# A change to a kernel

A Trainium2 kernel in Tile. Each change is traced through the code before it is run; then its result is given, and at the end why.

## The inputs

From the reference program:

~~~python
D_MODEL = 2048
BATCH = 1
SEQ = 128
DEPTH = 4
DEC_BATCH = 1
DEC_SEQ = 256
PAST_LEN = 128
GRID_W = 64
N_MIXERS = 3
HEAD_DIM = 128
EPS = 1e-6
NEG_INF = -1e30
ROPE_THETA = 10000.0
WIN_HEADS = D_MODEL // HEAD_DIM
WIN_KV_HEADS = WIN_HEADS // 4
WIN_WIDTH = WIN_HEADS * HEAD_DIM
WIN_KV_WIDTH = WIN_KV_HEADS * HEAD_DIM
WINDOW = 128
BLOCK = 128
NAT_HEADS = D_MODEL // HEAD_DIM
NAT_WIDTH = NAT_HEADS * HEAD_DIM
NAT_ROWS = 8
NAT_COLS = 16
NAT_QCOLS = 16
NAT_KCOLS = NAT_QCOLS + NAT_COLS
GMLP_WIDTH = 2 * D_MODEL
GMLP_GROUPS = 16
CHUNK = 128
kernel_name = 'hybrid_diffusion_prefix_step'
_drawn_inputs = setup_inputs
def setup_inputs(seed: int = 0) -> dict:
    key = jax.random.key(seed)
    ks = iter(jax.random.split(key, 32))
    nrm = lambda shape: jax.random.normal(next(ks), shape, jnp.float32)
    n_win, n_nat, n_gm = _n_of_kind(0), _n_of_kind(1), _n_of_kind(2)
    d = D_MODEL
    return {
        'x_prompt': nrm((BATCH, SEQ, d)),
        'x_sample': nrm((DEC_BATCH, DEC_SEQ, d)),
        'cache_win_k': nrm((DEC_BATCH, n_win, PAST_LEN, WIN_KV_HEADS, HEAD_DIM)),
        'cache_win_v': nrm((DEC_BATCH, n_win, PAST_LEN, WIN_KV_HEADS, HEAD_DIM)),
        'cache_nat_k': nrm((DEC_BATCH, n_nat, PAST_LEN, NAT_HEADS, HEAD_DIM)),
        'cache_nat_v': nrm((DEC_BATCH, n_nat, PAST_LEN, NAT_HEADS, HEAD_DIM)),
        'c': nrm((DEC_BATCH, d)),
        'c_ctx': nrm((d,)),
        'norm_g': 1.0 + 0.02 * nrm((DEPTH, d)),
        'w_ada': nrm((DEPTH, d, 3 * d)) * (0.2 * d ** -0.5),
        'b_ada': 0.02 * nrm((DEPTH, 3 * d)),
        'win_w_in': nrm((n_win, d, 2 * WIN_WIDTH + 2 * WIN_KV_WIDTH)) * d ** -0.5,
        'win_q_norm': 1.0 + 0.02 * nrm((n_win, HEAD_DIM)),
        'win_k_norm': 1.0 + 0.02 * nrm((n_win, HEAD_DIM)),
        'win_sink': nrm((n_win, WIN_HEADS)),
        'win_w_out': nrm((n_win, WIN_WIDTH, d)) * WIN_WIDTH ** -0.5,
        'nat_w_in': nrm((n_nat, d, 4 * NAT_WIDTH)) * d ** -0.5,
        'nat_q_norm': 1.0 + 0.02 * nrm((n_nat, HEAD_DIM)),
        'nat_k_norm': 1.0 + 0.02 * nrm((n_nat, HEAD_DIM)),
        'nat_rel_bias': 0.5 * nrm((n_nat, NAT_HEADS, 2 * NAT_ROWS - 1, 2 * NAT_COLS - 1)),
        'nat_w_out': nrm((n_nat, NAT_WIDTH, d)) * NAT_WIDTH ** -0.5,
        'gmlp_w_in': nrm((n_gm, d, 3 * GMLP_WIDTH)) * d ** -0.5,
        'gmlp_ln_g': 1.0 + 0.02 * nrm((n_gm, GMLP_WIDTH)),
        'gmlp_ln_b': 0.02 * nrm((n_gm, GMLP_WIDTH)),
        'gmlp_w_s': nrm((n_gm, GMLP_GROUPS, CHUNK, CHUNK)) * CHUNK ** -0.5,
        'gmlp_b_s': 1.0 + 0.02 * nrm((n_gm, GMLP_GROUPS, CHUNK)),
        'gmlp_w_out': nrm((n_gm, GMLP_WIDTH, d)) * GMLP_WIDTH ** -0.5,
    }
def setup_inputs(seed=0):
    import zlib
    import numpy as np
    out = dict(_drawn_inputs(seed))
    spreads = {}
    factors = {'cache_win_k': 8.0,
     'cache_win_v': 8.0,
     'cache_nat_k': 8.0,
     'cache_nat_v': 8.0,
     'norm_g': 2.816,
     'win_q_norm': 8.0,
     'win_k_norm': 2.699,
     'win_sink': 64.0,
     'win_w_out': 3.019,
     'nat_q_norm': 8.0,
     'nat_k_norm': 2.992,
     'nat_rel_bias': 8.0,
     'nat_w_out': 4.09,
     'gmlp_ln_g': 8.0,
     'gmlp_ln_b': 8.0,
     'gmlp_b_s': 8.0}
    for name, (base, spread) in spreads.items():
        noise = np.random.default_rng([zlib.crc32(name.encode()), seed]).standard_normal(out[name].shape)
        drawn = base * np.exp(spread * noise) if base else spread * noise
        out[name] = __import__('jax').numpy.asarray(drawn.astype(out[name].dtype))
    for name, factor in factors.items():
        out[name] = (out[name] * factor).astype(out[name].dtype)
    return out
~~~

## The kernel

This version passes the check below. Parts that the changes do not touch are left out, as marked.

~~~python
import heapq
import re
from itertools import chain
import concourse.bass as bass
import concourse.tile as tile
from concourse import mybir
from concourse.masks import make_identity
F32 = mybir.dt.float32
F32R = mybir.dt.float32r
BF16 = mybir.dt.bfloat16
AF = mybir.ActivationFunctionType
ALU = mybir.AluOpType
AX = mybir.AxisListType
P = 128
T = 384
D = 2048
EPS = 1e-6
NEG = -1e30
NR, NH, NL = 4, 3, 3
# ... lines 20 to 32 stand in the diff
    return bass.AP(ap.tensor, ap.offset, a)
class _Eng:
    def __init__(self, rec, name):
        self._r, self._n = rec, name
    def __getattr__(self, op):
        return lambda *a, **k: self._r.add(self._n, op, a, k)
class Rec:
    GRAIN = 8
    OUTS = ("out", "accum_out")
    def __init__(self, nc):
# ... lines 43 to 45 left out
        self.wr, self.rd, self.bank, self.tiles, self.main = {}, {}, {}, {}, None
        self.side, self.chunk = None, []
    @staticmethod
    def span(ap):
        if not hasattr(ap, "tensor"):
            ap = ap[:, :]
        name = re.match(r"[A-Za-z]+\d*", ap.tensor.name).group()
# ... lines 53 to 65 stand in the diff
        for s in ap.shape[1:]:
            n *= s
        return n
    def cost(self, e, op, a, k):
        n = self.cols(a[0] if a else k["out"])
        if e == "tensor":
            if op == "transpose":
                d = 84 if a[0].dtype == F32R else 109
            elif "tile_position" in k:
                d = 135
            elif a[2].dtype == F32R:
# ... lines 77 to 80 left out
        if e == "vector":
# ... lines 82 to 86 left out
            elif op == "scalar_tensor_tensor":
                d = n / 0.96 + (129 if hasattr(k["scalar"], "ap") else 70)
            elif op == "tensor_scalar":
# ... lines 90 to 93 left out
        if e == "scalar":
# ... lines 95 to 97 left out
            d += 95 if "accum_out" in k else 0
# ... lines 99 to 107 left out
    def add(self, e, op, a, k):
        i = len(self.ops)
        w = [k[x] for x in self.OUTS if x in k] + ([a[0]] if a else [])
        r = [v for x, v in k.items() if x not in self.OUTS] + list(a[1:])
# ... lines 112 to 137 stand in the diff
                    for x in self.rd.get((s[0], g), ()):
                        (order if self.ops[x][0] == e else data).add(x)
                if s[0][:2] == "bk" and e == "tensor":
                    x = self.bank.get(s[0])
                    if x is not None:
                        order.add(x)
                    self.bank[s[0]] = i
        if e == "tensor" and any(s and s[0] in ("hH", "hL") for s in r):
            if self.main is not None:
                order.add(self.main)
            self.main = i
            self.side = None
        elif e == "tensor" and (op == "transpose" or a[2].dtype == F32R):
            if self.side is None:
                self.side = i
            elif self.side != i:
                order.add(i - 1)
        else:
            self.side = None
        self.ops.append((e, op, a, k))
# ... lines 158 to 168 stand in the diff
            self.dep, self.dur, self.lat, self.eng, self.load = [], [], [], [], []
        order -= data
        self.dep.append([(x, True) for x in data] + [(x, False) for x in order])
        d, l = self.cost(e, op, a, k)
        self.dur.append(d)
        self.lat.append(l)
        self.eng.append("tensor vector scalar gpsimd sync".split().index(e))
        self.load.append(self.dma_bytes(a) / 395.0 if op == "dma_start" else 0)
    SEM = 45
    def join(self):
        for i, c in enumerate(self.chunk):
            if c != i:
                have = set(x for x, _ in self.dep[c])
# ... lines 182 to 191 left out
    def in_order(self, land=1500):
        n = len(self.ops)
        free, dma = [0.0] * 5, 0.0
        start, done = [0.0] * n, [0.0] * n
        for i in range(n):
# ... lines 197 to 200 left out
            if self.load[i]:
                dma = max(dma, t + 700) + self.load[i]
                done[i] = max(dma + land, t + self.lat[i])
# ... lines 204 to 206 left out
    def due(self, start):
        n = len(self.ops)
        late = [1e12] * n
        for i in range(n - 1, -1, -1):
            if self.eng[i] == 0:
                late[i] = start[i]
            for x, data in self.dep[i]:
                v = late[i] - (self.lat[x] + self.load[x] + self.SEM if data else 0)
                if v < late[x]:
                    late[x] = v
        return late
    MARGIN = 250
    def schedule(self, late, land=4000):
        n = len(self.ops)
        succ, left = [[] for _ in range(n)], [0] * n
        for i in range(n):
            left[i] = len(self.dep[i])
            for x, _ in self.dep[i]:
                succ[x].append(i)
        start, done = [0.0] * n, [0.0] * n
        free, dma = [0.0] * 5, 0.0
        wait, ready = [[] for _ in range(5)], [[] for _ in range(5)]
        key = [(float(i) if self.chunk[i] == i else -1.0) if self.eng[i] == 0 else late[i] for i in range(n)]
# ... lines 230 to 233 left out
        while count < n:
            best, be = None, None
            for e in range(5):
                if ready[e]:
                    t = free[e]
                elif wait[e]:
# ... lines 240 to 242 left out
                if best is None or t < best:
                    best, be = t, e
            e, t = be, best
            while wait[e] and wait[e][0][0] <= t:
# ... lines 247 to 249 left out
            if e in (1, 2) and wait[e]:
                end, hold = t + self.dur[i], None
                for est, j in wait[e]:
                    if est < end and late[j] < end and late[j] < late[i] and (hold is None or est < hold):
                        hold = est
                if hold is not None:
# ... lines 256 to 260 left out
            if self.load[i]:
                dma = max(dma, t + 700) + self.load[i]
                done[i] = max(dma + land, t + self.lat[i])
# ... lines 264 to 281 left out
class Net:
    def __init__(self, tc, pool, psum, dram, a):
        self.tc, self.nc, self.a = tc, Rec(tc.nc), a
        self.pe_t = self.dve_t = self.act_t = self.slot_t = 0.0
        self.lr = {}
        def t(name, cols, dt=F32):
            return pool.tile([P, cols], dt, name=name, tag=name)
        self.pool, self.seq = pool, 0
        self.hH, self.hL = t("hH", 16 * T, F32R), t("hL", 16 * T, F32R)
        self.pm, self.px = list(range(NPAIR)), []
        self.xt = [None] * NXP
# ... lines 293 to 303 stand in the diff
        self.mask = t("mask", 256, F32R)
        self.sel = t("sel", 4)
        self.spad = t("spad", 64)
        self.sT = t("sT", 32)
        self.normg = t("normg", 64)
        self.bada = t("bada", 192)
# ... lines 310 to 323 stand in the diff
        self.xs = dram.tile([P, 16 * T], F32, name="xs", tag="xs")
        self.misc = []
        self.headq, self.heads, self.head_gap = [], [], 99
        self.heads_done = 0
        self.convq, self.conv_limit, self.conv_done, self.burst = [], 0, 0, 1
        self.ada_half, self.ada_wait, self.ada_hold = -1, 0, False
# ... lines 330 to 337 left out
    def dma(self, out, in_):
        self.nc.sync.dma_start(out, in_)
    def _v(self, cost):
        self.dve_t = max(self.dve_t, self.slot_t) + cost
    def mm(self, out, lhsT, rhs, start, stop, **kw):
        self.pe_t += max(self._n(rhs) * (4 if rhs.dtype == F32 else 1), 128) / 2400 + 0.003
# ... lines 344 to 348 left out
    def tr(self, out, in_):
        self.pe_t += 0.084
        self.nc.tensor.transpose(out, in_, self.ident)
    def vtt(self, out, in0, in1, op):
        self._v(self._n(out) / 960 + 0.07)
        self.nc.vector.tensor_tensor(out=out, in0=in0, in1=in1, op=op)
    def vts(self, out, in0, s1, s2, op0, op1=None):
        self._v(self._n(out) / 1920 + 0.13)
        if op1 is None:
# ... lines 358 to 363 left out
    def vttr(self, out, in0, in1, op0, op1, scalar, acc):
        self._v(self._n(out) / 960 + 0.13)
        self.nc.vector.tensor_tensor_reduce(out=out, in0=in0, in1=in1, op0=op0, op1=op1, scale=1.0,
                                            scalar=scalar, accum_out=acc)
# ... lines 368 to 373 left out
    def act(self, out, in_, f=AF.Copy, **kw):
        self.act_t = max(self.act_t, self.slot_t) + self._n(in_) / 1190 + (0.25 if kw else 0.1)
        self.nc.scalar.activation(out, in_, f, **kw)
    def ev(self, out, in_):
        if self.act_t <= self.dve_t:
# ... lines 379 to 381 left out
    def split(self, h, l, src):
        self.act(h, src)
        self.vtt(l, src, h.bitcast(F32), ALU.subtract)
# ... lines 385 to 387 left out
    def new(self, tag, cols, dt=F32):
        self.seq += 1
        return self.pool.tile([P, cols], dt, name=f"{tag}_{self.seq}", tag=tag)
    def palloc(self, pref="m", dt=F32):
        for p in ((self.px, self.pm) if pref == "x" else (self.pm, self.px)):
            if p:
                i = p.pop(0)
                return i, self.new(f"pair{i}", 1536, dt)
        raise RuntimeError("no pair free")
    def prel(self, pr):
        i = pr[0]
        (self.pm if i < NPAIR else self.px).append(i)
    def scratch(self):
        a, b, c, d = (self.new(n, 896) for n in ("Pt", "PH", "PTH", "PLT"))
# ... lines 402 to 407 left out
    def stat(self):
        self.st_i = (self.st_i + 1) % len(self.st)
        return self.st[self.st_i]
    def gbank(self):
# ... lines 412 to 414 left out
        return self.bk[self.gl[self.g_i]]
    def abank(self):
        self.a_i = (self.a_i + 1) % len(self.al)
        return self.bk[self.al[self.a_i]]
    def banks(self, g, a):
        self.gl, self.al, self.g_i, self.a_i = g, a, -1, -1
    def start_stream(self, units):
        self.units = units
        self.idx, cnt = [], {"w": 0, "a": 0}
        for k, _ in units:
            k = "a" if k == "a" else "w"
            self.idx.append(cnt[k])
            cnt[k] += 1
        self.at = {q: [i for i, (k, _) in enumerate(units) if k == q] for q in "war"}
        self.freed, self.a_used = [False] * cnt["w"], 0
        self.at_a, self.a_last = {}, {}
        self.prepped = 0
# ... lines 432 to 440 stand in the diff
        while self.nd <= n and self.nd < len(self.units):
            k, m = self.units[self.nd][0], self.idx[self.nd]
            if k != "a" and m >= NR and not self.freed[m - NR]:
                break
            if k == "a":
# ... lines 446 to 449 left out
                self.at_a[self.nd] = self.new(tag, cols)
            self.dma(self.slot(self.nd), self.units[self.nd][1])
            self.nd += 1
    def prep(self, upto):
        while self.prepped <= upto and self.prepped < len(self.at["w"]):
# ... lines 455 to 461 left out
            self.lr[w] = self.dve_t
# ... lines 463 to 467 left out
    def take(self, pd=PD):
# ... lines 469 to 471 left out
        self.slot_t = self.pe_t
# ... lines 473 to 476 left out
        self.pe_t = max(self.pe_t, self.lr[w])
# ... lines 478 to 494 left out
    def bg(self):
        self.step_r()
        self.step_heads()
# ... lines 498 to 504 stand in the diff
                next(g)
            except StopIteration:
                self.misc.remove(g)
    def spawn(self, g):
# ... lines 509 to 512 left out
        self.misc.append(g)
    def step_heads(self):
# ... lines 515 to 521 left out
        if self.headq and self.head_gap >= HEAD_GAP[self.ada_layer] and self.headq[0][0]():
            g = self.headq.pop(0)[1]()
            next(g)
            self.heads.append(g)
            self.head_gap = 0
    def step_conv(self, burst=0):
        n, burst = 0, burst or self.burst
        while self.convq and n < burst and self.conv_done < self.conv_limit:
# ... lines 530 to 537 left out
    def force(self, what, cond):
        n = 0
        while not cond():
# ... lines 541 to 547 left out
    def dve_chunks(l):
        return 16 - 2 * len(PE_ADA[l]) - (2 * len(MAIN_CP) if l == 1 else 0)
    def ada_plan(self):
        self.aseq = []
        segs = [(0, 2)] + [(l, p) for l in (1, 2, 3) for p in range(3)]
        for s, (l, p) in enumerate(segs):
# ... lines 554 to 568 stand in the diff
        if half != self.ada_half:
            self.ada_half = half
# ... lines 571 to 599 stand in the diff
            self.ada_one()
    def mod(self, l, p, cond, c):
        col = cond * 48 + p * 16 + c
        return self.ada[l % 2][:, col:col + 1]
    def make_A(self, l, c0=0, n=16):
        ada = self.ada[l % 2].rearrange("p (c m) -> p c m", c=2)
        av = self.Av[l % 2].rearrange("p (c m) -> p c m", c=2)
        g = _bcast(self.normg[:, l * 16 + c0:l * 16 + c0 + n], 1, 2)
        self.vstt(av[:, :, c0:c0 + n], ada[:, :, 16 + c0:16 + c0 + n], 1.0, g, ALU.add, ALU.mult)
    def setup(self):
# ... lines 610 to 612 left out
        self.dma(craw, a["cT"])
        for i in range(NXP):
            self.xt[i] = self.new(f"pair{NPAIR + i}", 1536)
            self.dma(self.xt[i], a["xT"][:, i * 1536:(i + 1) * 1536])
# ... lines 617 to 622 left out
        self.vstt(th, th, 1.0, craw, ALU.add, ALU.mult)
        self.vts(self.sT, th, 0.5, None, ALU.mult)
        self.pad_s()
        nc.scalar.dma_start(self.normg, a["normg"])
        nc.scalar.dma_start(self.bada, a["bada"])
# ... lines 628 to 631 left out
    def setup2(self, step):
        crow, rtmp = self.cbc, self.aux
        if step == 0:
            self.dma(crow[0:2, :], self.a["crow"])
            self.dma(self.sink, bass.AP(self.a["sink"].tensor, 0, [[0, P], [1, 32]]))
            self.act(self.identR, self.ident)
        elif step < 3:
            r = crow[0:2, (step - 1) * 1024:step * 1024]
            self.act(rtmp[0:2, :1024], r, AF.Tanh, scale=0.5)
            self.vstt(rtmp[0:2, :1024], rtmp[0:2, :1024], 1.0, r, ALU.add, ALU.mult)
            self.vts(r, rtmp[0:2, :1024], 0.5, None, ALU.mult)
        elif step == 3:
            self.dma(self.srow, crow[0:2, :])
    def ssq(self, b, last):
        if b == 0:
            self.act(self.S, self.xc(b), AF.Square)
        else:
            self.sq = self.sqs[b % 2]
            self.act(self.sq, self.xc(b), AF.Square)
            if not last:
                self.vtt(self.S, self.S, self.sq, ALU.add)
    def rstd1(self, bank):
        st, st2 = self.stat(), self.stat()
        for n, src in enumerate((self.S, self.sq)):
# ... lines 656 to 658 left out
        self.vts(st[:, :3], bank[:, :3], 1.0 / D, EPS, ALU.mult, ALU.add)
        self.pow(st2[:, :3], st[:, :3])
        self.rst = st2
    def rstd2(self, bank):
        for t in range(3):
            d = self.diag[:, t * P:(t + 1) * P]
            self.vts(d, self.ident, self.rst[:, t:t + 1], None, ALU.mult)
# ... lines 666 to 686 left out
        self.ada_hold = True
# ... lines 688 to 744 left out
    def x_load(self, l, b):
        i = NPAIR + b // 4
        if b % 4 == 0:
            self.force("xpair", lambda: i in self.px)
            self.px.remove(i)
            self.xt[b // 4] = self.new(f"pair{i}", 1536)
        src = self.a["xT"] if l == 0 else self.xs
        self.dma(self.xc(b), src[:, b * T:(b + 1) * T])
    def w_out(self, l, parts, pairs):
        last = l == 3
        lag = []
        def store(b):
            self.dma((self.a["y"] if last else self.xs)[:, b * T:(b + 1) * T], self.xc(b))
# ... lines 758 to 764 left out
        banks = self.bk[4:6]
# ... lines 766 to 773 left out
        for p in range(parts):
            self.force("conv", lambda: self.conv_done >= 8 * p + 8)
            self.burst = 1
            if p == parts - 1:
                for i in pairs:
                    self.prel(i)
                assert len(self.pm) == NPAIR, self.pm
                self.scratch()
            for b in range(16):
# ... lines 783 to 788 left out
                for cond, lo, hi in ((0, 0, P), (1, P, T)):
                    xs = self.xc(b)[:, lo:hi]
                    self.vstt(xs, bank[:, lo:hi], self.mod(l, 2, cond, b), xs, ALU.mult, ALU.add)
                if p == parts - 1:
                    lag.append(b)
                if p == parts - 1 and b >= 12:
                    self.ada_hold = True
                if b < 15 or p < parts - 1:
                    self.bg()
                if p == parts - 1 and not last:
                    if b == 14:
                        units(0, CUT[0])
                    for n, cp in enumerate(PE_ADA[l + 1][:-2]):
                        if b == WO_AT[n]:
                            self.pe_ada_mm(self.bk[5])
                        elif b == WO_AT[n] + 1:
                            self.pe_ada_out(l + 1, cp, self.bk[5])
            self.conv_limit = max(self.conv_limit, 8 * p + 24)
        flush()
        if not last:
            units(CUT[0], CUT[1])
            self.rstd1(self.bk[7])
            units(CUT[1], CUT[2])
            self.rstd2(self.bk[6])
            units(CUT[2], 16)
            store(15)
            def outs(c):
                self.pe_ada_out(l + 1, PE_ADA[l + 1][c - 2], banks[c])
                if c == 0:
                    self.act(self.arow, banks[1][:, :256])
# ... lines 819 to 825 stand in the diff
        xv = X.rearrange("p (h a b f) -> p h a b f", h=4, a=2, b=2)
        tv = tmp.rearrange("p (h a b f) -> p h a b f", h=4, a=2, b=2)
        sv = S.rearrange("p (a b f) -> p a b f", a=2, b=2)
        for b in range(2):
            self.vtt(tv[:, :, :, b, :], xv[:, :, :, 1 - b, :], _bcast(sv[:, :, b, :], 1, 4), ALU.mult)
        x3 = X.rearrange("p (h d) -> p h d", h=4)
        self.vtt(x3, x3, _bcast(C, 1, 4), ALU.mult)
        self.vtt(X, X, tmp, ALU.add)
        self.prel(ti)
    def evac3(self, bk3, pr):
        for t in range(3):
            self.act(pr[:, t * 512:(t + 1) * 512], bk3[t])
    def k_gen(self, kind, li, grp, pi):
        pr = pi[1]
        st, st2, st3 = self.stat(), self.stat(), self.stat()
        yield
        self.squares(pr, st, 0, 6)
        yield
        self.squares(pr, st, 6, 12)
        yield
        self.vts(st2, st, 1.0 / P, EPS, ALU.mult, ALU.add)
        self.pow(st3, st2)
        yield
        for t in range(3):
            if t == 0 or kind == "nat":
                for h in range(4):
                    o = slice(t * 512 + h * P, t * 512 + h * P + P)
                    self.vstt(pr[:, o], pr[:, o], st3[:, t * 4 + h:t * 4 + h + 1], self.gk, ALU.mult, ALU.mult)
            else:
                X = pr[:, t * 512:(t + 1) * 512]
                self.rope(X, self.aux[:, 512 + (t - 1) * P:512 + t * P], self.aux[:, 768 + (t - 1) * P:768 + t * P])
                for h in range(4):
                    o = slice(t * 512 + h * P, t * 512 + h * P + P)
                    self.vts(pr[:, o], pr[:, o], st3[:, t * 4 + h:t * 4 + h + 1], None, ALU.mult)
            if t == 0:
# ... lines 861 to 863 left out
                self.dma(dst[:, n:n + 512], pr[:, :512])
            else:
                yield
        if kind == "win":
            c3 = pr[:, :512].rearrange("p (h d) -> p h d", h=4)
            self.vtt(c3, c3, _bcast(self.gq, 1, 4), ALU.mult)
            self.ck = self.new("ck", 1024, F32R)
# ... lines 871 to 873 left out
        for m in range(3):
            bank = self.abank()
            for i in range(4):
# ... lines 877 to 881 left out
                self.tr(bank[:, i * P:(i + 1) * P], pr[:, t * 512 + h * P:t * 512 + h * P + P])
# ... lines 883 to 885 left out
            elif m < 2:
                part = [d.rearrange("p (h x) -> p h x", h=4)[:, 2 * m:2 * m + 2, :256] for d in (dH, dL)]
                self.split(*part, bank.rearrange("p (h x) -> p h x", h=2))
            else:
                self.split(self.ck[:, :512], self.ck[:, 512:], bank)
# ... lines 891 to 893 left out
    def v_block(self, bk3, kind, li, grp):
        lo, hi, ri = self.palloc("m", F32R), self.palloc("m", F32R), self.palloc("x")
# ... lines 896 to 909 left out
    def q_gen(self, kind, li, grp, pi):
        pr = pi[1]
        st, st2, st3 = self.stat(), self.stat(), grp["cq"]
# ... lines 913 to 929 left out
    def head(self, kind, li, h, grp, kvg, zz):
# ... lines 931 to 935 left out
        bank, pr = self.abank(), grp["q"][1]
# ... lines 937 to 977 left out
        for t, lo, hi, src in seg:
# ... lines 979 to 990 left out
        for t, lo, hi, _ in seg:
# ... lines 992 to 1005 left out
        for lo, hi, b in ((0, 512, b0), (512, 896, b1[:, :T])):
# ... lines 1007 to 1042 left out
    def cache_gen(self, kind, n, grp):
        pi = self.palloc("x")
        pr = pi[1]
# ... lines 1046 to 1049 left out
        if kind == "win":
            kh, kl = (k[1].rearrange("p (h x) -> p h x", h=4)[:, :, 256:] for k in grp["k"])
            self.split(kh, kl, pr[:, :512].rearrange("p (h x) -> p h x", h=4))
        else:
            self.ck = self.new("ck", 1024, F32R)
            self.split(self.ck[:, :512], self.ck[:, 512:], pr[:, :512])
        self.cv = self.new("cv", 1024, F32R)
        self.split(self.cv[:, :512], self.cv[:, 512:], pr[:, 512:1024])
        self.prel(pi)
        grp["cache"] = True
    def tables_load(self, kind, li):
# ... lines 1061 to 1063 left out
        g = lambda t, o: self.dma(t, bass.AP(a["gvec"].tensor, o, [[0, P], [1, P]]))
        self.dma(t[:, 512:768], a["masks"][:, 0:256] if kind == "win" else a["masks"][:, 256:512])
        if kind == "win":
            g(self.gk, li * 512 + 256)
            g(self.gq, li * 512)
            for i, (tab, off) in enumerate((("rcos", 0), ("rsin", 128), ("rcos", 256), ("rsin", 384))):
                self.dma(self.aux[:, i * 256:(i + 1) * 256], a[tab])
# ... lines 1071 to 1078 left out
    def tables(self, kind):
        t = self.tb[1]
        self.act(self.mask, t[:, 512:768])
        if kind == "win":
            for i in range(4):
                v = self.aux[:, i * 256:(i + 1) * 256].rearrange("p (t d) -> p t d", t=2)
                self.vtt(v, v, _bcast(t[:, i * P:(i + 1) * P], 1, 2), ALU.mult)
        self.prel(self.tb)
    def attn_layer(self, l, kind, li):
# ... lines 1088 to 1099 left out
        def queue(grp, kvg):
            for i in range(4):
# ... lines 1102 to 1110 left out
                self.headq.append((ready, lambda h=h: self.head(kind, li, h, grp, kvg, self.zz)))
        def load():
            self.tables_load(kind, li)
        grps = [{"n": g, "cq": self.cqs[g]} for g in range(4)]
        if kind == "win":
# ... lines 1116 to 1121 stand in the diff
                self.v_block(bks[1], kind, li, kvg)
                self.spawn(self.gate_gen())
                z0 = 4
# ... lines 1125 to 1158 left out
        self.ada_need(l, 2)
        self.w_out(l, 2, self.zp)
        assert not self.heads and not self.headq and len(self.pm) == NPAIR, (self.heads, self.pm)
# ... lines 1162 to 1173 stand in the diff
            self.dma(lnb, bass.AP(a["lnb"].tensor, nb * 512, [[0, P], [1, 512]]))
        def loads2(nb):
            self.dma(wsb, a["wsT"][:, nb * 256:(nb + 1) * 256])
            self.dma(bsb, bass.AP(a["bs"].tensor, nb * 256, [[0, P], [1, 256]]))
        for nb in range(8):
# ... lines 1179 to 1184 stand in the diff
                nc.vector.bn_stats(bnv[:, t, nb, :], pr[:, t * 512:(t + 1) * 512])
            if nb == 0:
                loads(0)
                loads2(0)
            self.bg()
        st, st2 = self.stat(), self.stat()
        for t in range(3):
            nc.vector.bn_aggr(self.mv[:, 2 * t:2 * t + 2], bnv[:, t])
        self.vts(st[:, :3], self.mv.rearrange("p (t s) -> p s t", s=2)[:, 1, :], EPS, None, ALU.add)
        self.pow(st2[:, :3], st[:, :3])
        def norm_gen(nb):
            pr = vp[nb][1]
            for t in range(3):
                v = pr[:, t * 512:(t + 1) * 512]
                self.vts(v, v, self.mv[:, 2 * t:2 * t + 1], st2[:, t:t + 1], ALU.subtract, ALU.mult)
                self.vtt(v, v, lng, ALU.mult)
                self.vtt(v, v, lnb, ALU.add)
                yield
            if nb < 7:
                loads(nb + 1)
        def mix_gen(cb, ub, zb):
            nb, r = cb // 4, cb % 4
            pr = vp[nb][1]
            bank = self.abank()
            gi = r // 2
            for t in range(3):
                self.mm(bank[:, t * P:(t + 1) * P], pr[:, t * 512 + r * P:t * 512 + (r + 1) * P],
                        wsb[:, gi * P:(gi + 1) * P], True, True)
            t1 = t1t[:, (cb % 2) * T:(cb % 2 + 1) * T]
            tv = t1.rearrange("p (t i) -> p t i", t=3)
            self.vtt(tv, bank[:, :T].rearrange("p (t i) -> p t i", t=3), _bcast(bsb[:, gi * P:(gi + 1) * P], 1, 3), ALU.add)
            if r == 3:
# ... lines 1217 to 1225 stand in the diff
                loads2(nb + 1)
        ut, zt, t1t = self.new("Pt", 896), self.new("PH", 896), self.new("PLT", 896)
        ubs = [ut[:, :T], ut[:, T:2 * T]]
        zbs = [zt[:, :T], zt[:, T:2 * T]]
        for cb in range(32):
            ub, zb = ubs[cb % 2], zbs[cb % 2]
            if cb == 0:
                self.spawn(norm_gen(0))
            blocks = iter(self.a_blocks(2, True) if cb == 31 else chain(self.a_blocks(1), self.a_blocks(1)))
# ... lines 1235 to 1239 left out
            self.vstt(zb, zb, 1.0, bank[:, :T], ALU.add, ALU.mult)
            self.spawn(mix_gen(cb, ub, zb))
            if cb % 4 == 1 and cb < 28:
                self.spawn(norm_gen(cb // 4 + 1))
# ... lines 1244 to 1246 left out
        self.ada_need(l, 2)
        self.w_out(l, 4, gp)
        assert len(self.pm) == NPAIR, self.pm
    def pe_ada_unit(self, bank, u, i, r):
        pad = self.spad.rearrange("p (k m) -> p k m", k=2)
        for j in range(2):
            kc = 2 * u + j
            w = self.sT[:, 2 * kc:2 * kc + 2] if u else pad[:, j, :]
            for part in range(2):
                g = 2 * j + part
                self.pe_t -= 0.32
                self.mm(bank[32 * g:32 * g + (2 if u else 32), :256], w, r[:, j * 512 + part * 256:j * 512 + part * 256 + 256],
# ... lines 1259 to 1266 left out
    def pe_ada_out(self, l, cp, small):
        for k in range(2):
            self.mm(small[:, 256 + k * 4:260 + k * 4], self.arow[:, k * P:(k + 1) * P], self.sel, True, True)
        out = self.ada[l % 2].rearrange("p (c a k) -> p c a k", c=2, a=3)[:, :, 0:2, 2 * cp:2 * cp + 2]
        bb = self.bada[:, l * 48:l * 48 + 48].rearrange("p (a k) -> p a k", a=3)[:, 0:2, 2 * cp:2 * cp + 2]
        for cond in range(2):
            self.vtt(out[:, cond], small[:, 256:264].rearrange("p (k a c) -> p c a k", c=2, a=2)[:, cond], bb, ALU.add)
        self.make_A(l, 2 * cp, 2)
    def step_r(self):
        if self.r_done:
            cp, pi = self.r_done
            self.pe_ada_out(self.ada_layer + 1, cp, self.bk[self.r_bank])
            self.prel(pi)
            self.r_done = self.r_bank = None
        while self.pos < len(self.units) and self.units[self.pos][0] == "r":
# ... lines 1282 to 1286 left out
            bank = self.bk[self.r_bank]
# ... lines 1288 to 1293 left out
    def startup(self):
        kb, vb, sb = self.bk[0:3], self.bk[3:6], self.bk[6:8]
# ... lines 1296 to 1328 left out
        for cp in range(9):
# ... lines 1330 to 1332 left out
            def between(u):
                if cp == 0 and u == 3:
                    self.rstd1(sb[1])
                elif cp == 0 and u == 5:
# ... lines 1337 to 1340 left out
                elif u == 5:
# ... lines 1342 to 1344 left out
                elif u == 7:
# ... lines 1346 to 1371 left out
        self.px = list(range(NPAIR, NPAIR + NXP))
        return kb, vb
    def gate_gen(self):
        for h in range(4):
# ... lines 1376 to 1378 left out
            self.vstt(z, th, 1.0, z, ALU.add, ALU.mult)
# ... lines 1380 to 1382 left out
    def plan(self):
        a, u = self.a, []
        self.r_cps, late, ends = list(MAIN_CP), [], []
        def out(l, o):
            r = []
            for b in range(16):
                r.append(("w", o[b]))
                if l < 3:
                    for n, cp in enumerate(PE_ADA[l + 1]):
                        if cp < 6 and b == WO_AT[n]:
                            r += [("a", a["w_ada0"][l + 1, cp, j]) for j in range(8)]
                    if b == 14:
                        t = [("a", a["w_ada0"][l + 1, cp, j]) for cp in (6, 7) for j in range(8)]
# ... lines 1396 to 1403 stand in the diff
                li = l // 3
                B = lambda nb: [a["win_B"][li, nb, k] for k in range(8)]
                k, v, q = B(4), B(5), [B(i) for i in range(4)]
                z = [[a["win_Z%d" % li][p, b] for p in range(2)] for b in range(16 if li else 12)]
                if l == 0:
# ... lines 1409 to 1412 left out
                    u.append(("w", a["win_G"][7]))
# ... lines 1414 to 1416 left out
                for g in range(4):
# ... lines 1418 to 1421 left out
                    at.append(len(u))
                    u += [("w", s) for s in zs]
                for g in reversed(range(len(MAIN_CP) if l == 0 else 0)):
                    for j in reversed(range(8)):
                        u.insert(at[g] + R_AT[j], ("r", a["w_ada0"][1, MAIN_CP[g], j]))
                u += [("w", a["win_O"][li, 0, b]) for b in range(16)] + out(l, a["win_O"][li, 1])
            elif l == 1:
                B = lambda nb: [a["nat_B"][nb, k] for k in range(8)]
# ... lines 1430 to 1434 left out
            else:
                u += [("w", a["gm_V"][nb, k]) for nb in range(8) for k in range(8)]
                for cb in range(31):
                    u += [("w", a["gm_U"][p, cb]) for p in range(2)]
                    u += [("w", a["gm_Z"][p, cb]) for p in range(2)]
                u += [("w", a[n][p, 31]) for p in range(2) for n in ("gm_U", "gm_Z")]
                u += [("w", a["gm_O"][p, b]) for p in range(3) for b in range(16)] + out(l, a["gm_O"][3])
            ends.append(len(u))
        for end, t in reversed(list(zip(ends, late))):
# ... lines 1444 to 1446 left out
    def run(self):
        self.ada_layer = 0
        self.plan()
        self.setup()
# ... lines 1451 to 1457 stand in the diff
            elif l == 1:
                self.attn_layer(l, "nat", 0)
            else:
# ... lines 1461 to 1468 left out
def _arrays(inp):
# ... lines 1470 to 1478 left out
    o["bada"] = f["b_ada"].reshape(4, 48, P).transpose(2, 0, 1).reshape(P, 192)
# ... lines 1480 to 1482 left out
    o["w_adaT"] = wa.reshape(4, 2, 1024, 48, P).transpose(0, 3, 1, 4, 2)
# ... lines 1484 to 1536 left out
def build(shapes):
# ... lines 1538 to 1544 left out
    with tile.TileContext(nc) as tc:
        with tc.tile_pool(name="sb", bufs=1) as pool, \
                tc.tile_pool(name="ps", bufs=1, space=bass.MemoryType.PSUM) as psum, \
                tc.tile_pool(name="dr", bufs=1, space=bass.MemoryType.DRAM) as dram, \
# ... lines 1549 to 1563 left out
~~~

## The check

Each version is built for the chip and then run in the instruction-level simulator with its race detector on. The run must end, and the outputs must be finite and agree with the reference within bounds. A version can fail by a data race, a semaphore race, a deadlock, NaN or inf, wrong values, a read of memory that it has not written, or a refusal by the build. The simulator fills memory that was never written with NaN and refuses most reads of bytes that still belong to an earlier tile. Tile gives a tile its slot at its first write; tiles of one tag take their slots in the order in which the code first writes them, while other ready work may be reordered; a deadlock over slots is found when the kernel is built. The race detector takes semaphore waits and drains, with what follows from them, as order. Queue order serves between TensorE's matmuls and transposes, except in the row-tile case below; on another engine it does not order a compute instruction's write after an earlier compute instruction's read, whatever the distance. It also counts as data races, when nothing orders them, two engines on one PSUM bank and 32-partition quadrant, reads included; two matmuls from different row tiles of one tiling mode into one bank and quadrant; and two Pool instructions in which different Q7 cores both read or both write the same 16 partitions, the cores being counted from each operand's start partition. A wait on an engine's compute instruction covers its earlier compute instructions. Most reads of SBUF or PSUM bytes last written under another tensor's name are refused, padding included.

## Change 1, to the kernel above

~~~diff
--- before.py
+++ after.py
@@ -20,13 +20,13 @@
 ADA_SLACK = 1.2
 HEAD_GAP = (3, 4, 4, 3)
 WO_AT = (5, 10)
-MAIN_CP = (2, 3)
+MAIN_CP = ()
 R_AT = (1, 3, 5, 6, 8, 9, 11, 12)
 TAIL = 2
-PE_ADA = {1: (4, 5, 6, 7), 2: (6, 7), 3: (6, 7)}
+PE_ADA = {1: (6, 7), 2: (6, 7), 3: (6, 7)}
 CUT = (4, 7, 10)
 RD, PD = 5, 2
-NPAIR, NXP = 9, 4
+NPAIR, NXP, NAR = 8, 4, 3
 def _bcast(ap, axis, n):
     a = [list(x) for x in ap.ap]
     a.insert(axis, [0, n])
@@ -53,13 +53,17 @@
         p = [[int(v) for v in x] for x in ap.ap]
         if name in ("i", "o"):
             return None
-        if name in ("xs", "srow"):
-            return name, 0, 8, name
-        if name[:2] == "bk":
-            return name, 0, 8, name
-        lo = int(ap.offset) % max(p[0][0], 1)
-        hi = lo + sum(s * (n - 1) for s, n in p[1:] if s > 0) + 1
-        return name, lo, hi, ap.tensor.name
+        if name in ("xs", "srow") or name[:2] == "bk":
+            return name, (0,), ap.tensor.name
+        lo = [int(ap.offset) % max(p[0][0], 1)]
+        for st, n in p[1:-1]:
+            lo = [x + st * j for x in lo for j in range(n if st else 1)]
+        st, n = p[-1]
+        G = Rec.GRAIN
+        g = set()
+        for x in lo:
+            g.update(range(x // G, (x + st * (n - 1)) // G + 1))
+        return name, g, ap.tensor.name
     @staticmethod
     def cols(ap):
         n = 1
@@ -112,26 +116,25 @@
         w = [self.span(x) for x in w]
         r = [self.span(x) for x in r if hasattr(x, "ap") or hasattr(x, "tensor")]
         data, order = set(), set()
-        G = self.GRAIN
         for s in r + w:
             if s:
                 t = self.tiles.get(s[0])
-                if t is None or t[0] != s[3]:
+                if t is None or t[0] != s[2]:
                     for x in t[1] if t else ():
                         (order if self.ops[x][0] == e else data).add(x)
-                    self.tiles[s[0]] = s[3], [i]
+                    self.tiles[s[0]] = s[2], [i]
                 elif t[1][-1] != i:
                     order.add(t[1][0])
                     t[1].append(i)
         for s in r:
             if s:
-                for g in range(s[1] // G, (s[2] - 1) // G + 1):
+                for g in s[1]:
                     x = self.wr.get((s[0], g))
                     if x is not None:
                         data.add(x)
         for s in w:
             if s:
-                for g in range(s[1] // G, (s[2] - 1) // G + 1):
+                for g in s[1]:
                     x = self.wr.get((s[0], g))
                     if x is not None:
                         (order if self.ops[x][0] == e == "tensor" else data).add(x)
@@ -158,11 +161,11 @@
         self.chunk.append(i if self.side is None else self.side)
         for s in r:
             if s:
-                for g in range(s[1] // G, (s[2] - 1) // G + 1):
+                for g in s[1]:
                     self.rd.setdefault((s[0], g), []).append(i)
         for s in w:
             if s:
-                for g in range(s[1] // G, (s[2] - 1) // G + 1):
+                for g in s[1]:
                     self.wr[s[0], g] = i
                     self.rd[s[0], g] = []
         if not hasattr(self, "dep"):
@@ -293,11 +296,12 @@
         self.raw = [t(f"raw{i}", 1024) for i in range(NR)]
         self.H = [t(f"H{i}", 1024, F32R) for i in range(NH)]
         self.L = [t(f"L{i}", 1024, F32R) for i in range(NL)]
-        self.araw = [None, None]
+        self.araw = [None] * NAR
+        self.prod = t("prod", 1024)
         self.cbc = t("cbc", 2048)
         self.qT = t("qT", 2 * T, F32R)
         self.aux = t("aux", 1536)
-        self.junk = t("junk", 1024, BF16)
+        self.junk = t("junk", P, BF16)
         self.ident = t("ident", P)
         self.identR = t("identR", P, F32R)
         self.ones = t("ones", P)
@@ -310,14 +314,13 @@
         self.sink = t("sink", 32)
         self.gk, self.gq = t("gk", P), t("gq", P)
         self.ada = [t(f"ada{i}", 96) for i in range(2)]
-        self.accA = t("accA", 32)
+        self.accA = t("accA", 64)
         self.Av = [t(f"Av{i}", 32) for i in range(2)]
         self.st = [t(f"st{i}", 12) for i in range(6)]
         self.st_i = 0
         self.sm = [t(f"sm{i}", 24) for i in range(2)]
         self.cqs = [t(f"cq{i}", 12) for i in range(4)]
         self.c12 = t("c12", 12)
-        self.bn = t("bn", 3 * 8 * 6)
         self.mv = t("mv", 6)
         self.bk = [psum.tile([P, 512], F32, name=f"bk{i}", tag=f"bk{i}") for i in range(8)]
         self.srow = dram.tile([2, D], F32, name="srow", tag="srow")
@@ -432,9 +435,9 @@
     def a_place(self, n):
         if n < 64:
             n = n % 12
-            return (f"pair{n}", 1536) if n < 8 else (("araw0", "araw1", "ck", "cv")[n - 8], 1024)
-        n %= 11
-        return (f"pair{n}", 1536) if n < 9 else (("ck", "cv")[n - 9], 1024)
+            return (f"pair{n}", 1536) if n < 7 else (("araw0", "araw1", "araw2", "ck", "cv")[n - 7], 1024)
+        n %= 10
+        return (f"pair{n}", 1536) if n < 8 else (("ck", "cv")[n - 8], 1024)
     def slot(self, i):
         return self.at_a[i][:, :1024] if self.units[i][0] == "a" else self.raw[self.idx[i] % NR]
     def dma_upto(self, n):
@@ -498,7 +501,6 @@
         if max(self.dve_t, self.act_t) < self.pe_t + 2:
             self.step_misc()
         self.step_conv()
-        self.step_ada()
     def step_misc(self):
         for g in list(self.misc):
             try:
@@ -554,15 +556,16 @@
             if p == 2:
                 nbs = [32 + c for c in range(16)]
             else:
-                nbs = [part * 16 + c for c in range(8 * p, 8 * p + 8) for part in range(2) if c < self.dve_chunks(l)]
+                nbs = [part * 16 + c for part in range(2) for c in range(8 * p, 8 * p + 8) if c < self.dve_chunks(l)]
             for n, half in enumerate((0, 1) if s % 2 == 0 else (1, 0)):
                 self.aseq += [(l, p, nb, i, half, n) for i, nb in enumerate(nbs)]
         self.ada_at = self.ada_dma = 0
     def ada_fetch(self):
-        while self.ada_dma < min(self.ada_at + 2, len(self.aseq)):
+        while self.ada_dma < min(self.ada_at + NAR, len(self.aseq)):
             l, _, nb, _, half, _ = self.aseq[self.ada_dma]
-            self.araw[self.ada_dma % 2] = self.new(f"araw{self.ada_dma % 2}", 1024)
-            self.dma(self.araw[self.ada_dma % 2], self.a["w_adaT"][l, nb, half])
+            i = self.ada_dma % NAR
+            self.araw[i] = self.new(f"araw{i}", 1024)
+            self.dma(self.araw[i], self.a["w_adaT"][l, nb, half])
             self.ada_dma += 1
     def ada_one(self):
         l, p, nb, i, half, second = self.aseq[self.ada_at]
@@ -571,29 +574,20 @@
             for cond in range(2):
                 self.dma(self.cbc[:, cond * 1024:(cond + 1) * 1024],
                          self.srow[cond:cond + 1, half * 1024:(half + 1) * 1024].to_broadcast([P, 1024]))
-            self.ada_wait = 1
-            return
-        r = self.araw[self.ada_at % 2]
-        for cond in range(2):
-            acc = self.accA[:, cond * 16 + i:cond * 16 + i + 1]
-            if second:
-                init, out = acc, self.ada[l % 2][:, cond * 48 + nb:cond * 48 + nb + 1]
-            else:
-                init, out = self.bada[:, l * 48 + nb:l * 48 + nb + 1], acc
-            self.vttr(self.junk, r, self.cbc[:, cond * 1024:(cond + 1) * 1024], ALU.mult, ALU.add, init, out)
+        r = self.araw[self.ada_at % NAR]
+        for cond, o in enumerate((self.prod, r)):
+            self.vtt(o, r, self.cbc[:, cond * 1024:(cond + 1) * 1024], ALU.mult)
+            k = second * 32 + cond * 16 + i
+            self.act(o, o, accum_out=self.accA[:, k:k + 1])
         self.ada_at += 1
-    def step_ada(self):
-        if self.ada_at >= len(self.aseq) or self.ada_hold:
-            return
-        self.ada_fetch()
-        if self.ada_wait > 0:
-            self.ada_wait -= 1
-            return
-        l, p = self.aseq[self.ada_at][:2]
-        if l > self.ada_layer + 1 or (self.ada_layer == 0 and (l, p) == (1, 2)):
-            return
-        if self.dve_t + 2.4 <= self.pe_t + ADA_SLACK:
-            self.ada_one()
+        if second and (self.ada_at == len(self.aseq) or self.aseq[self.ada_at][:2] != (l, p)):
+            n = (i + 1) // (1 if p == 2 else 2)
+            self.vtt(self.accA[:, :32], self.accA[:, :32], self.accA[:, 32:], ALU.add)
+            acc = self.accA[:, :32].rearrange("p (c m) -> p c m", c=2)
+            out = self.ada[l % 2].rearrange("p (c m) -> p c m", c=2)
+            for j, o in enumerate((32,) if p == 2 else (8 * p, 16 + 8 * p)):
+                b = _bcast(self.bada[:, l * 48 + o:l * 48 + o + n], 1, 2)
+                self.vtt(out[:, :, o:o + n], acc[:, :, j * n:j * n + n], b, ALU.add)
     def ada_need(self, l, p):
         while self.ada_at < len(self.aseq) and self.aseq[self.ada_at][:2] <= (l, p):
             self.ada_fetch()
@@ -819,7 +813,7 @@
             self.outs = outs
     def squares(self, pr, st, lo, hi):
         for i in range(lo, hi):
-            self.act(self.junk[:, :P], pr[:, i * P:(i + 1) * P], AF.Square, accum_out=st[:, i:i + 1])
+            self.act(self.junk, pr[:, i * P:(i + 1) * P], AF.Square, accum_out=st[:, i:i + 1])
     def rope(self, X, C, S):
         ti = self.palloc("x")
         tmp = ti[1][:, :512]
@@ -1116,6 +1110,7 @@
             kvg, z0 = {"n": 0}, 0
             if l == 0:
                 bks = self.startup()
+                self.ada_need(1, 1)
                 self.banks([6, 7, 0, 1], [2, 3, 4, 5])
                 self.tables(kind)
                 kb(bks[0], kvg)
@@ -1162,12 +1157,11 @@
     def gmlp_layer(self, l):
         a, nc = self.a, self.nc
         self.banks([0, 1, 2, 3, 4, 5], [6, 7])
-        vp, gp = [], []
+        vp, gp, gch = [], [], []
         self.gdone = 0
         self.convq = [((lambda c=c: self.gdone > c),
-                       (lambda c=c: gp[c // 4][1][:, (c % 4) * T:(c % 4 + 1) * T])) for c in range(32)]
+                       (lambda c=c: gch[c])) for c in range(32)]
         self.conv_limit = self.conv_done = 0
-        bnv = self.bn.rearrange("p (t n s) -> p t n s", t=3, n=8)
         lng, lnb, wsb, bsb = self.aux[:, :512], self.aux[:, 512:1024], self.aux[:, 1024:1280], self.aux[:, 1280:1536]
         def loads(nb):
             self.dma(lng, bass.AP(a["lng"].tensor, nb * 512, [[0, P], [1, 512]]))
@@ -1179,6 +1173,8 @@
             bk3 = self.b_block(self.h_ahead(l) if nb == 0 else None)
             vp.append(self.palloc())
             pr = vp[nb][1]
+            if nb == 0:
+                bnv = self.new("PTH", 896)[:, :144].rearrange("p (t n s) -> p t n s", t=3, n=8)
             for t in range(3):
                 self.act(pr[:, t * 512:(t + 1) * 512], bk3[t], AF.Gelu_apprx_tanh)
                 self._v(0.6)
@@ -1217,9 +1213,17 @@
                 self.prel(vp[nb])
             yield
             self.vtt(t1, t1, ub, ALU.mult)
-            if r == 0:
+            if cb == 0:
+                for tag in ("ck", "cv"):
+                    t = self.new(tag, 1024)
+                    gch.extend((t[:, :T], t[:, T:2 * T]))
+            elif cb < 4:
+                pass
+            elif r == 0:
                 gp.append(self.palloc())
-            g = gp[nb][1][:, r * T:(r + 1) * T]
+            if cb > 3:
+                gch.append(gp[-1][1][:, r * T:(r + 1) * T])
+            g = gch[cb]
             self.vstt(g, t1, 0.5, zb, ALU.mult, ALU.mult)
             self.gdone = cb + 1
             if r == 3 and nb < 7:
@@ -1396,8 +1400,8 @@
                         r += t[:CUT[0]]
                         t = t[CUT[0]:]
                     elif b == 15:
-                        r += t[:11 - CUT[0]]
-                        late.append(t[11 - CUT[0]:])
+                        r += t[:10 - CUT[0]]
+                        late.append(t[10 - CUT[0]:])
             return r
         for l in range(4):
             if l in (0, 3):
@@ -1451,7 +1455,7 @@
         for l in range(4):
             self.ada_layer = l
             if l:
-                self.ada_need(l, 0)
+                self.ada_need(min(l + 1, 3), 1 if l < 3 else 2)
                 self.make_A(l, 0, min(8, self.dve_chunks(l)))
             if l in (0, 3):
                 self.attn_layer(l, "win", l // 3)
~~~

### Trace

1. The hunks in order:
   - Constants: `MAIN_CP` becomes empty, `PE_ADA[1]` becomes (6, 7), `NPAIR` goes 9 to 8, `NAR` is 3.
   - `span` returns a set of 8-element grains in place of one interval, and `add` iterates it.
   - `araw` has three slots, `prod` is new, `junk` is [P, 128] BF16, `accA` has 64 columns, `bn` is gone.
   - `a_place` uses 7 pairs, araw0..2, ck and cv for n < 64, then 8 pairs, ck and cv.
   - `step_ada` is gone; `ada_one` uses a multiply, then an ACT sum, then one finish per segment.
   - `ada_need(1, 1)` follows `startup`; the starts of layers 1 and 2 need the next layer's parts, and layer 3's start needs its own (3, 2).
   - gMLP: bn statistics go to a `PTH` tile, and gated chunks 0 to 3 go to `ck` and `cv`.
   - `plan` cuts at 10 in place of 11.

2. Does the new `span` lose an access? `Rec` reorders by it, so a lost grain would swap a read and a write. `lo` starts at offset mod row. `for st, n in p[1:-1]` expands every middle dimension, and a zero step counts once. The last dimension takes `range(x // G, (x + st * (n - 1)) // G + 1)`, which is inclusive and covers the gaps of a strided run. For `bnv[:, 1, 2, :]` the start is 48 + 12 = 60, run 60..65, grains 7 and 8. A two-dimensional AP leaves `lo` with one start. The names `xs` and `srow` and the bank names give `(0,)`, which the loops iterate like a set. The tuple has shrunk to three entries, and the printed uses are `s[0]`, `s[1]` and `s[2]`. The set covers every touched element.

3. Is a slot's rename still ordered? `t[0] != s[2]` makes the first access under a new name depend on every access of the old one, and later accesses depend on that first one. This does not depend on grains, so the reuse of pairs, ck and cv stays ordered.

4. Does `ada_fetch` overwrite a live araw slot? At `ada_at` = 0 it loads items 0, 1, 2 into slots 0, 1, 2. At `ada_at` = 1 it loads item 3 into slot 0, whose item 0 was consumed in the previous trip. In general item `ada_at + 2` takes the slot of item `ada_at - 1`. Startup's a-units use these tags earlier; the n ≥ 64 places do not include araw. Items prefetched past a segment's end stay until the next need. It closes.

5. Are all accA columns written before the whole-tile add? The first segment is (0, 2) with i = 0..15. First half: k = cond * 16 + i covers 0..31; second half: 32..63. The add of `accA[:, :32]` and `accA[:, 32:]` therefore reads 64 written columns. Later (l, 1) segments have i = 0..7 and add stale finite sums in the rest, which are not copied out.

6. Are the outputs placed correctly? For (1, 0), `dve_chunks(1)` = 16 - 4 - 0 = 12, so 8 chunks per part and the last i is 15, n = 8. The new order is part-major: part 0 at acc 0..7, part 1 at 8..15, and `o` is 0 and 16. For (1, 1), c = 8..11, n = 4, `o` is 8 and 24. For p = 2, n = 16 and `o` = 32. Shapes are [P, 2, n] on each operand. Chunks 12..15 come from `PE_ADA` pairs 6 and 7. All 16 chunks are supplied.

7. Are the products legal? `vtt` writes fp32 to `prod` or in place to `r`, and the ACT Copy in place has `accum_out`, a form that the Trainium skill's ScalarE page names as an accumulator output. `vttr`, the printed 1024-wide user of `junk`, is gone; `squares` writes 128 columns. It closes.

8. Is `cbc` valid without the removed `ada_wait` return? The wait was pacing: the DMA that writes `cbc` precedes the multiplies in code, and `Rec` and Tile see the write. `srow` comes from setup2 step 3. Setup2 uses `aux` as scratch, and `tables` reads rope data in `aux` right after `ada_need(1, 1)`, so setup2 belongs before that point. The call that places it is left out.

9. Does an early segment overwrite modulation still needed? `ada_need(1, 1)` in layer 0 writes ada0 columns 32..47 of layer 0, then ada1. Layer 1's start needs (2, 1): it finishes (1, 2) in ada1 and writes ada0 after layer 0's `w_out`. Layer 2 needs (3, 1), layer 3 needs (3, 2). Parity keeps the live buffer apart. The `make_A` for chunks 8..11 is in unprinted lines; layers 2 and 3 already have 12 chunks.

10. Do the a-units meet live pairs? Startup cycles 12 places: 7 + 3 + 2. Layer 1's units are n = 64..79: places 4..9, 0..3, then 4..9 again, so ten distinct places before the late six. `w_out` runs `units(0, 4)`, `(4, 7)`, `(7, 10)` and `(10, 16)` after releasing the pairs, and the assert wants all 8 free. The cut of 10 - 4 = 6 at b = 15 matches the place count.

11. Does the gMLP run out of pairs? Eight `vp` take all of `pm`. Chunk 0 takes ck and cv, two chunks of 384 in each 1024. At cb = 3 `prel(vp[0])` frees one pair; cb = 4 allocates it. One more pair frees every four chunks; at the end 7 gp are held and 1 is free, and releasing 7 gives 8 for the assert. `gch` has 4 entries at cb = 0, then entry 4 at cb = 4 and 31 at cb = 31, with generators spawned in order.

12. Are ck and cv overwritten before the conversion reads them? In layer 2's last part `force("conv", conv_done >= 32)` precedes the units that carry the next a-loads (after b = 14, prefetch about five units). The old bytes are read first in code order, and the rename rule holds it.

13. Does `PTH` still serve when bnv takes it? `w_out`'s scratch allocated it, and the statistics feed h. `bnv` is created after `b_block` for nb = 0, whose matmuls need every h chunk. Pt, PH and PLT are taken later for ut, zt and t1t; PTH is not among them. It closes, except that the scratch views are unprinted.

14. Does SBUF grow? Bytes per partition: pair12 -6144, bn -576, junk -1792, accA +128, araw2 +4096, prod +4096: -192. It shrinks.

15. Can attention do with 12 pairs in place of 13? z takes 4, k two, v two, with q, raw and temporary pairs taken from the x list first. The allocation points that would settle it are left out, as are any other callers of `step_ada`.

16. No printed line leads to a failure. The riskiest new access is the gated data in ck and cv, closed by the forced conversion before the a-loads. The remaining doubt is a pair shortage in the unprinted attention lines, which would stop the build. The forecast is that the version passes.

Verdict before the run: it passes the check (chance of passing: 77 in 100).

### Result

The version passed the check. It also gave the right result on a Trainium2 chip.

## Why change 1 passed

A near version deadlocked:

~~~text
DeadlockException: Deadlock detected!
Tile ck_549_675 (needed by I-14149, InstTensorScalarPtr from kernel.py::284) is waiting for a slot of tag 'ck' of pool 'sb' (bufs=1); all of that tag's slots are held by ck_548_674.
If the tiles on a line above must be live at the same time, raise bufs= for their tag or give some of them another tag.
  line 1558, in kernel: nc, _ = build({n: v.shape for n, v in arrays.items()})
  line 1547, in build: with tile.TileContext(nc) as tc:
~~~

From that version to this one:

~~~diff
--- before.py
+++ after.py
@@ -1215,5 +1215,7 @@
             self.vtt(t1, t1, ub, ALU.mult)
             if cb == 0:
-                gch.extend(self.new(tag, 1024)[:, i * T:(i + 1) * T] for tag in ("ck", "cv") for i in range(2))
+                for tag in ("ck", "cv"):
+                    t = self.new(tag, 1024)
+                    gch.extend((t[:, :T], t[:, T:2 * T]))
             elif cb < 4:
                 pass
~~~

The change gives the first four gated chunks no pair. They go into `ck` and `cv`, and the pool has `bufs=1`, so each tag can hold one live tile.

The line that keeps this right is `t = self.new(tag, 1024)`. It runs once per tag, and `gch.extend((t[:, :T], t[:, T:2 * T]))` cuts two 384-column chunks from that one tile, 768 of 1024 columns.

The near version called `self.new` inside the generator, once per chunk. That made two `ck` tiles and two `cv` tiles. The message names `ck_549_675`, needed by I-14149, an InstTensorScalarPtr. This is likely the `vstt` that writes chunk 1. The slot was held by `ck_548_674`, chunk 0.

Chunk 0 must stay live until its conversion reads it. `gmlp_layer` sets `self.conv_limit` to 0 and `w_out` forces the conversions, so that read likely comes after chunk 1's write in program order. The write waits for the release, and the release waits behind the write.

The deciding rule, one slot for all tiles of a `bufs=1` tag, comes from the message and the pool line. That deadlock is found while building, so no program exists to reach a chip.

The trace in hindsight. The forecast was right. Step 11 decided it with "two chunks of 384 in each 1024", and step 12 closed the later reuse through the forced conversions. Neither stated that a tag holds only one live tile, which is what the near version broke. Steps 8, 9, 13 and 15 rested partly on left-out lines. The pass settles the doubts of step 15: 12 pairs suffice for attention, and no remaining call needs `step_ada`. It also settles for this run the order of setup2 against `ada_need(1, 1)` and the unprinted `make_A` chunks.

To carry over. When chunks move into a tag of a `bufs=1` pool, count the `new` calls per tag that are live together: chunks live together can be slices of one tile; as separate tiles they need a raised `bufs=` for the tag or another tag for some of them.
